# A change to a kernel

A Trainium2 kernel in raw Bass. Each change is traced through the code before it is run; then its result is given, and at the end why.

## The inputs

From the reference program:

~~~python
D_MODEL = 1024
BATCH = 1
SEQ = 256
DEPTH = 2
N_MIXERS = 2
N_MAMBA = (DEPTH + 1) // 2
N_MOBA = DEPTH // 2
SSM_EXPAND = 2
SSM_D_INNER = SSM_EXPAND * D_MODEL
SSM_HEAD_DIM = 64
SSM_HEADS = SSM_D_INNER // SSM_HEAD_DIM
SSM_GROUPS = 8
SSM_HEADS_PER_GROUP = SSM_HEADS // SSM_GROUPS
SSM_STATE = 128
SSM_CONV = 4
SSM_CHUNK = 256
SSM_CONV_DIM = SSM_D_INNER + 2 * SSM_GROUPS * SSM_STATE
SSM_IN_DIM = SSM_D_INNER + SSM_CONV_DIM + SSM_HEADS
ATTN_HEAD_DIM = 64
ATTN_HEADS = D_MODEL // ATTN_HEAD_DIM
MOBA_BLOCK = 256
MOBA_TOPK = 3
MOBA_Q_CHUNK = 16
ALIBI_MAX_BIAS = 8.0
D_FF = 2816
RMS_EPS = 1e-6
N_CONV_LAYERS = (DEPTH + N_MIXERS - 1) // N_MIXERS
N_NSA_LAYERS = DEPTH // N_MIXERS
CONV_WIDTH = 31
N_HEADS = 16
HEAD_DIM = 64
N_KV = 4
GROUP = N_HEADS // N_KV
ROT_DIM = HEAD_DIM // 4
ROPE_THETA = 500000.0
CMP_LEN = 32
CMP_STRIDE = 16
CMP_HIDDEN = 256
SEL_LEN = 64
SEL_TOPK = 16
WINDOW = 512
Q_BLOCK = 128
FFN_CONV_WIDTH = 3
EPS = 1e-6
PROJ_COLS = sum(PROJ_SIZES)
def setup_inputs(seed=0):
    out = dict(first_inputs(seed))
    for name, value in second_inputs(seed + 1).items():
        if name != "x":
            out[name + "_2"] = value
    return out
def setup_inputs(seed=0):
    import zlib
    import numpy as np
    out = dict(_drawn_inputs(seed))
    spreads = {}
    factors = {'ssm_conv_b': 6.036,
     'ssm_d': 4.882,
     'ssm_norm_w': 2.967,
     'conv_b_pw1_2': 3.838,
     'conv_ln_b_2': 4.021,
     'nsa_q_norm_2': 8.0,
     'nsa_kc_norm_2': 8.0,
     'nsa_ks_norm_2': 8.0,
     'nsa_kw_norm_2': 8.0,
     'nsa_pe_k_2': 8.0,
     'ffn_b_dw_2': 4.318}
    for name, (base, spread) in spreads.items():
        noise = np.random.default_rng([zlib.crc32(name.encode()), seed]).standard_normal(out[name].shape)
        drawn = base * np.exp(spread * noise) if base else spread * noise
        out[name] = __import__('jax').numpy.asarray(drawn.astype(out[name].dtype))
    for name, factor in factors.items():
        out[name] = (out[name] * factor).astype(out[name].dtype)
    return out
~~~

## The kernel

This version passes the check below. Parts that the changes do not touch are left out, as marked.

~~~python
from contextlib import ExitStack
import numpy as np
import concourse.bass as bass
from concourse import mybir
F32 = mybir.dt.float32
BF16 = mybir.dt.bfloat16
F32R = mybir.dt.float32r
ALU = mybir.AluOpType
ACT = mybir.ActivationFunctionType
AX_X = mybir.AxisListType.X
P = 128
L = 256
D = 1024
KD = D // P
# ... lines 15 to 17 left out
INNER = 2048
KI = INNER // P
SH = 32
# ... lines 21 to 25 left out
NCMP = 15
EPS = 1e-6
TRI = L + P
# ... lines 29 to 47 left out
for _name, _n in [("norm_g", 6 * KD), ("mod_b", 6 * 24), ("conv_w", 4 * 32), ("conv_b", 32),
                  ("dt_bias", SH), ("a_log", SH), ("ssm_d", KI), ("ssm_norm", KI), ("final_g", KD),
# ... lines 50 to 63 left out
def constants():
# ... lines 65 to 85 left out
    cos, sin, rope = np.ones((P, L)), np.zeros((P, L)), np.zeros((P, P))
# ... lines 87 to 101 left out
        self.eng, self.sem, self.n, self.off = eng, sem, 0, 0
    def link(self, ins, behind=0):
# ... lines 104 to 106 left out
def build(nc, x_in, c_in, vec_in, small_in, con_in, mod_in, w_in, out):
    with ExitStack() as ctx:
        def sb(name, shape, dt=F32):
            return ctx.enter_context(nc.sbuf_tensor(name, shape, dt))
        def sem(name):
            return ctx.enter_context(nc.semaphore(name))
# ... lines 113 to 117 left out
        ones = sb("ones", [P, P])
# ... lines 119 to 122 left out
        H = sb("H", [P, KD, L])
        rstd = sb("rstd", [P, 2 * L])
        rtok = sb("rtok", [P, 2])
# ... lines 126 to 158 left out
        Z = part(0, KI, L)
        XBC = part(KI * L, 2 * KI, L)
        Z_lo = rounded("Z_lo", 0, KI, L)
        Z_hi = rounded("Z_hi", KI * L, KI, L)
        at = 3 * KI * L
        cum_r = rounded("cum_r", at, TRI)
        sel_r = rounded("sel_r", at + TRI, SH)
        id_bf = nc.alloc_sbuf_tensor_at("id_bf", [P, P], BF16, offset=arena_at + 4 * (at + TRI + SH))
        mask_bf = nc.alloc_sbuf_tensor_at("mask_bf", [P, P], BF16, offset=arena_at + 4 * (at + TRI + 3 * SH))
# ... lines 168 to 182 left out
        YBUF = 4
        Yt = H[:, 0:YBUF, :]
        sqz = H[:, YBUF:KD, :]
# ... lines 186 to 215 left out
        V_nsa = part(4096, 2, 512)
        PC = part(5120, 4, L)
        st32 = part(16712, 2, 32)
        sqb = part(16776, 512)
        sq12 = part(19808, 12, L)
        inv_rep = sq12.rearrange("p a t -> p (a t)")
        inv12 = part(19808 + 12 * L, 48)
        rope_g = part(19808 + 12 * L + 48, 3, P)
        kdiag = part(19808 + 12 * L + 48 + 3 * P, P)
        zk2 = part(17888, 16, 60)
        UP = part(0, KD, 30 + L)
        CV = part(2304, KD, L)
        sgb = part(4352, 2, L)
        TAPS = 9
        taps = part(4864, TAPS, L)
        acc = ctx.enter_context(nc.psum_tensor("acc", [P, 4, 512], F32))
        gu = ctx.enter_context(nc.psum_tensor("gu", [P, 4, 512], F32))
        up, stat, misc = gu[:, 0:2, :], gu[:, 2, :], gu[:, 3, :]
        def acc_t(m):
            return acc[:, m // 2, (m % 2) * L:(m % 2 + 1) * L]
        def v1(name, col=0, n=1):
            return vec[:, VEC[name] + col:VEC[name] + col + n]
        def cs(name, a, b):
            return con[:, CON[name] + a:CON[name] + b]
        ident = cs("ident", 0, P)
        vec_landed, con_landed, small_landed, x_landed = (sem(s) for s in (
            "vec_landed", "con_landed", "small_landed", "x_landed"))
        slot_landed = [sem(f"slot_landed{i}") for i in range(RING)]
        mod_landed = [sem(f"mod_landed{i}") for i in range(MRING)]
# ... lines 245 to 251 stand in the diff
        mod_used = sem("mod_used")
        mod_reduced = sem("mod_reduced")
        modvec_ready = sem("modvec_ready")
        setup_done = sem("setup_done")
        c_landed = sem("c_landed")
        cact_ready = sem("cact_ready")
        x_ready = sem("x_ready")
        down_ready = sem("down_ready")
        sq_ready = sem("sq_ready")
        stat_ready = sem("stat_ready")
        rcp_ready = sem("rcp_ready")
        spread_ready = sem("spread_ready")
        root_ready = sem("root_ready")
        xn_ready = sem("xn_ready")
        h_ready = sem("h_ready")
        pair_free = sem("pair_free")
        silu_ready = sem("silu_ready")
        dwc_ready = sem("dwc_ready")
        hi_ready = sem("hi_ready")
        split_ready = sem("split_ready")
        hid_hi_ready = sem("hid_hi_ready")
        hid_ready = sem("hid_ready")
        presum_ready = sem("presum_ready")
        tap_ready = sem("tap_ready")
        tap_added = sem("tap_added")
        raw_ready = sem("raw_ready")
        misc_ready = sem("misc_ready")
        xt_ready = sem("xt_ready")
        misc_used = sem("misc_used")
        aux_v = sem("aux_v")
        aux_s = sem("aux_s")
        bc_ready = sem("bc_ready")
# ... lines 284 to 291 left out
        sqz_ready = sem("sqz_ready")
# ... lines 293 to 372 left out
        def _(pool):
# ... lines 374 to 376 left out
                    pool.dma_start(mring[:, n % MRING, :, :], mod_in[MOD_ORDER[n]]).then_inc(late_landed[n % MRING], 16)
            def attention(units, base, Pb, out=None):
                def low(j):
                    pool.wait_ge(ohi_ready, base["o"] + j + 1)
                    pool.tensor_tensor(O_lo[:, j, :], O[:, j, :], O_hi[:, j, :].bitcast(F32), ALU.subtract).then_inc(h_ready, 1)
                units = list(units)
                per = len(units) // KD
                for u in range(len(units) + 1):
                    if u < len(units):
                        b = u % PBUF
                        pool.wait_ge(norm_ready, base["u"] + u + 1)
                        for tt, (c0, c1) in enumerate(((0, P), (P, TRI))):
                            ins = pool.tensor_tensor(Pb[b][:, :, c0:c1], Pb[b][:, :, c0:c1],
                                                     psum_[:, b, tt, :].unsqueeze(2).to_broadcast([P, 2, c1 - c0]),
                                                     ALU.mult)
                        ins.then_inc(p_ready, 1)
                    t = u - LAG - 3
                    if t >= 0 and (t + 1) % per == 0:
                        low(t // per)
                for j in range((len(units) - LAG - 2) // per, KD):
                    low(j)
            def ssm(n0):
                pool.wait_ge(con_landed, 16)
                pool.wait_ge(slot_done, n0)
                pool.tensor_tensor(sel_r[:, :], ident[:, 0:SH], ident[:, SH:2 * SH], ALU.add)
                pool.tensor_copy(id_bf[:, :], ident)
                pool.tensor_copy(mask_bf[:, :], cs("mask_sq", 0, P)).then_inc(sel_ready, 1)
                load_mods(2 * MSLOTS + MRING, 2 * MSLOTS + 8 + MRING)
                for m in range(KI):
# ... lines 406 to 414 stand in the diff
                    pool.wait_ge(sq_ready, SQ_AT[name] + m + 1)
                    if m >= 2:
                        pool.wait_ge(sq_added, 7 * i + m - 1)
                    pool.tensor_tensor(sqr[:, 0, :], sqr[:, 0, :], sqr[:, square_at(m), :], ALU.add).then_inc(sq_added, 1)
                pool.wait_ge(row_ready, i + 1)
                folded = [s + 6 * it for it in range(ROUNDS - 1) for s in FOLD_AT] if name in FOLDS else []
                done = 0
                for f in range(NF):
                    pool.wait_ge(pair_free, FREE_AT[name] + f + 1)
                    both = cp[:, f % 2, :, 0:L]
                    pool.tensor_tensor(both, both, row.unsqueeze(1).to_broadcast([P, 2, L]), ALU.mult).then_inc(scaled_ready, 1)
                    while done < len(folded) and slot_of(f) >= folded[done] + 2:
                        n = FOLDS[name] + MRING + done
                        load_mods(n, n + 1)
                        done += 1
                assert done == len(folded)
            load_mods(GATE_SLOT, GATE_SLOT + MRING)
            ffn("ffn0")
            load_mods(2 * MSLOTS - 4 + MRING, 2 * MSLOTS + MRING)
            ssm(AT_SLOT["ssm"])
            load_mods(2 * MSLOTS + 8 + MRING, 3 * MSLOTS + MRING)
            ffn("ffn1")
            ffn("ffn2")
            load_mods(5 * MSLOTS + MRING, NMOD * MSLOTS)
            attention(pairs_moba(), UNITS["moba"], Pb_moba)
            ffn("ffn3")
            for i, m in enumerate(CONV_POOL):
                pool.wait_ge(tap_ready, 31 * i + 1)
                for tap in range(1, 31):
                    n = 30 * i + tap - 1
                    pool.wait_ge(tap_ready, 31 * i + tap + 1)
                    pool.tensor_tensor(CV[:, m, :], CV[:, m, :], taps[:, n % (TAPS - 1), :], ALU.add).then_inc(tap_added, 1)
# ... lines 447 to 451 left out
        def _(pe):
            state = dict(h=0, free=0, sq=0, misc=0, split=0, hid=0, rcp=0, presum=0, conv=0)
# ... lines 454 to 457 left out
            def sum_tiles(src, n, presum=True):
# ... lines 459 to 461 left out
                for m in range(n):
# ... lines 463 to 467 left out
                    for tt in range(2):
                        ins = mm(stat[:, tt:tt + 1], src[:, m, tt * P:(tt + 1) * P], ones[:, 0:1],
                                 start=(m == 0 and tt == 0), stop=(m == n - 1), skip_group_check=True)
                ins.then_inc(stat_ready, 1)
                spread_root()
            def spread_root(bank=stat):
                state["rcp"] += 1
                pe.wait_ge(rcp_ready, state["rcp"])
                for tt in range(2):
                    ins = mm(bank[:, L + tt * P:L + (tt + 1) * P], rtok[:, tt:tt + 1].to_broadcast([P, P]), ident,
                             start=(tt == 0), stop=True, skip_group_check=True)
                ins.then_inc(spread_ready, 1)
# ... lines 480 to 496 left out
            def ffn(name):
# ... lines 498 to 517 left out
                def square_sums():
                    state["sq"] += KD
                    pe.wait_ge(sq_added, 7 * (i + 1))
                    for tt in range(2):
                        ins = mm(acc[:, 3, tt:tt + 1], sqr[:, 0, tt * P:(tt + 1) * P], ones[:, 0:1], start=(tt == 0),
                                 stop=True, skip_group_check=True)
                    ins.then_inc(stat_ready, 1)
                def clear():
                    for b in range(4):
                        if b == 3:
                            pe.wait_ge(row_ready, i + 1)
                        mm(acc[:, b, :], zeros[:, 0:P], zeros[:, 0:1].to_broadcast([P, 512]), start=True, stop=True,
# ... lines 530 to 543 left out
                square_sums()
# ... lines 545 to 585 left out
            def ssm(n0):
# ... lines 587 to 616 left out
                mm(misc[:, c0 + P:c0 + L], dta[:, 1, :], tri1, start=False, stop=True, skip_group_check=True)
                mm(misc[:, c0 + L:c0 + TRI], dta[:, 0, :], tri0[:, P:L], start=True, stop=False, skip_group_check=True)
                misc_step(mm(misc[:, c0 + L:c0 + TRI], dta[:, 1, :], tri1, start=False, stop=True, skip_group_check=True))
                with pe.Fori(0, 3) as it:
                    for n in range(RING, 2 * RING):
                        pair_of(n, it)
                state["free"] += 24
                state["split"] += 25
                pe.wait_ge(sel_ready, 1)
                pe.wait_ge(misc_used, 2)
                pe.wait_ge(pair_free, state["free"])
                def transpose_x(n):
                    if n >= 1:
                        pe.wait_ge(xt_used, n)
                    for tt in range(2):
                        for e in range(2):
                            ins = pe.transpose(misc[:, (2 * tt + e) * P:(2 * tt + e + 1) * P],
                                               XBC[:, 2 * n + e, tt * P:(tt + 1) * P], ident)
                    ins.then_inc(xt_ready, 1)
                def y(j):
                    pe.wait_ge(w_ready, j + 1)
                    if j >= 2:
                        pe.wait_ge(y_free, j - 1)
                    dst = [up[e * HD:(e + 1) * HD, j % 2, 0:L] for e in range(2)]
                    for e in range(2):
                        h = 2 * j + e
                        mm(dst[e], XT[:, 0, h * HD:(h + 1) * HD], Wd[:, j % WBUF, e, 0:L], start=True, stop=False,
                           skip_group_check=True)
                    for e in range(2):
                        h = 2 * j + e
# ... lines 647 to 659 stand in the diff
                        if j % 2 == 0:
                            if g >= 2:
                                pe.wait_ge(w_ready, 2 * (g - 1))
                            Bg, Cg = XBC[:, KI + g, :], XBC[:, KI + GRP + g, :]
                            mm(acc[:, 2 + g % 2, 0:L], Bg[:, 0:P], Cg, start=True, stop=True, skip_group_check=True)
                            mm(acc[:, 2 + g % 2, L:TRI], Bg[:, P:L], Cg[:, P:L], start=False, stop=True,
                               skip_group_check=True).then_inc(cb_ready, 1)
                        for h in (2 * j, 2 * j + 1):
                            if h >= 2:
                                pe.wait_ge(exp_ready, h - 1)
# ... lines 670 to 687 stand in the diff
                    for k in range(KI):
                        if m == 0:
                            state["h"] += 1
                            pe.wait_ge(h_ready, state["h"])
                        ins = three(acc_t(m), buffer_of(n0, 24 + m), slice(k * P, (k + 1) * P), Z_hi[:, k, :],
# ... lines 693 to 698 stand in the diff
                    pe.wait_ge(pair_free, state["free"] - 1)
                    w = landed(n0 + j)
                    for k in range(KD):
                        for tt in range(2):
                            ins = mm(up[:, state["free"] % 2, tt * L:(tt + 1) * L], H[:, k, tt * P:(tt + 1) * P],
                                     w[:, k * L:(k + 1) * L], start=(k == 0 and tt == 0), stop=(k == KD - 1),
                                     skip_group_check=True)
                    ins.then_inc(slot_done, 1)
                    state["free"] += 1
            def pairs(n0, count):
                for j in range(count):
                    if j >= 2:
                        pe.wait_ge(pair_free, state["free"] - 1)
                    pair(n0 + j, up[:, state["free"] % 2, :], H, first=(j == 0))
                    state["free"] += 1
            def attention(units, base, Pb, out=None):
                units = list(units)
                n = len(units)
                both = ((0, slice(0, HD)), (1, slice(HD, P)))
                for u in range(n + LAG + 1):
                    if u < n:
                        a = units[u]
                        if u >= 1:
                            pe.wait_ge(mask_done, base["u"] + u)
                        for e, rows in both:
                            mm(acc[:, e, 0:P], a["q"][rows, a["tile"], 0:P], a["k"][rows, a["kt"], 0:P], start=True,
                               stop=True, skip_group_check=True)
                        for e, rows in both:
                            ins = mm(acc[:, e, P:TRI], a["q"][rows, a["tile"], P:L], a["k"][rows, a["kt"], :],
# ... lines 728 to 792 left out
            def sum_tiles_plain(src):
                for i, m in enumerate(CONV_ORDER):
# ... lines 795 to 799 left out
                    ins = mm(stat[:, 0:L], ones[:, :], src[:, m, :], start=(i == 0), stop=(i == KD - 1),
                             skip_group_check=True)
                ins.then_inc(stat_ready, 1)
# ... lines 803 to 807 left out
            def nsa(n0):
                qk = [(0, Q), (2, Q), (4, Q), (6, Q), (0, KS), (0, KW)]
                f0 = state["free"]
                def rotate(j):
# ... lines 812 to 820 left out
                    for i in (2 * j, 2 * j + 1):
                        for tt in range(2):
                            c = 4 * i + 2 * tt
                            ins = mm(stat[:, c:c + 2], sq12[:, i, tt * P:(tt + 1) * P], cs("block", 0, P)[:, 0:P:HD],
                                     start=(c == 0), stop=True, skip_group_check=True)
                    if j == 5:
                        ins.then_inc(stat_ready, 1)
# ... lines 828 to 882 left out
                hidden(0, 0, stat)
                hidden(0, 1, stat)
# ... lines 885 to 941 left out
        def _(act):
            state = dict(x=0, h=0, xn=0, stat=0, free=0, hid=0, silu=0, dwc=0, misc=0, aux_v=0, mod=0, spread=0)
            order = Chain(act, s_done)
            def root(width, bank=stat):
                state["stat"] += 1
                state["spread"] += 1
                act.wait_ge(stat_ready, state["stat"])
                act.activation(rtok[:, :], bank[:, 0:2], ACT.Sqrt, scale=1.0 / width,
                               bias=eps[:, 0:1]).then_inc(root_ready, 1)
            def norm(scale, shift=None, mod=False, dest=H, own=False, parts=False, hi=None):
# ... lines 952 to 958 left out
                root(D)
# ... lines 960 to 1003 left out
            def ffn(n0, conv=False):
                width = L if conv else LS
                high(n0, 2)
                def after(s, it):
# ... lines 1008 to 1015 left out
                    if s == 0:
                        root(D, acc[:, 3, :])
                    if s + 3 + 6 * (it if isinstance(it, int) else 0) < FSLOTS:
                        high(n0, s + 3, it)
                    if s == 0:
                        act.wait_ge(spread_ready, state["spread"])
# ... lines 1022 to 1049 left out
            def ssm(n0):
# ... lines 1051 to 1056 left out
                        ins = act.activation(XBC[:, c, :], up[:, s % 2, t * L:(t + 1) * L], ACT.Identity,
                                             scale=v1("conv_w", 96 + c), bias=v1("conv_b", c))
                    ins.then_inc(lead_ready, 1)
                def silu(s):
                    act.wait_ge(pair_free, f0 + s + 1)
                    act.activation(XBC[:, 2 * s:2 * s + 2, :], XBC[:, 2 * s:2 * s + 2, :], ACT.Silu).then_inc(silu_ready, 1)
                aux_wait()
                act.activation(e, e, ACT.Exp).then_inc(aux_s, 1)
                act.activation(negA, v1("a_log", 0, SH), ACT.Exp).then_inc(aux_s, 1)
                act.wait_ge(aux_s, 2)
                act.activation(lnu, e, ACT.Ln, bias=ones[:, 0:1]).then_inc(aux_s, 1)
                for s in range(24):
                    if s < 16:
                        lead(s)
                    else:
                        if s == 16:
                            silu(15)
                        act.wait_ge(slot_done, n0 + s + 1)
                        act.activation(Z[:, 2 * (s - 16):2 * (s - 16) + 2, :], up[:, s % 2, :].rearrange("p (a t) -> p a t", a=2),
                                       ACT.Silu).then_inc(pair_free, 1)
                    if s < 23:
                        high(n0, s + 2)
                    if 1 <= s <= 15:
                        silu(s - 1)
                    if s == RING:
                        act.wait_ge(misc_ready, 2)
                        act.activation(cum_r[:, :], misc[:, 2 * SH:2 * SH + TRI], ACT.Copy).then_inc(aux_s, 1)
                state["free"] += 24
                state["silu"] += 16
                def high_z(m):
# ... lines 1087 to 1092 stand in the diff
                    for e in range(2):
                        h = 2 * j + e
                        act.wait_ge(bc_ready, h + 1)
                        act.activation(Wd[:, j % WBUF, e, 0:L], acc[:, h % 2, 0:L], ACT.Exp, bias=nacT[:, 0, h:h + 1])
                        act.activation(Wd[:, j % WBUF, e, L:TRI], acc[:, h % 2, L:TRI], ACT.Exp,
                                       bias=nacT[:, 1, h:h + 1]).then_inc(exp_ready, 1)
                    if j >= 4:
                        high_z(j - 4)
                for m in range(KI - 4, KI):
                    high_z(m)
                act.wait_ge(y_done, KI)
                high(n0, 25)
                high(n0, 26)
                root(INNER)
                for s in range(27, 32):
                    high(n0, s)
            def attention(units, base, Pb, out=None):
                n = len(list(units))
                per = n // KD
                def high_out(j):
                    act.wait_ge(o_taken, base["o"] + j + 1)
                    act.activation(O_hi[:, j, :], O[:, j, :], ACT.Copy).then_inc(ohi_ready, 1)
                for u in range(n + LAG):
                    if u >= LAG:
                        t = u - LAG
                        act.wait_ge(t_done, base["u"] + t + 1)
                        if t >= 2:
                            act.wait_ge(o_done, base["u"] + t - 1)
                        act.activation(PT[:, t % 2, :, :], acc[:, 2:4, 0:TRI], ACT.Copy).then_inc(pt_ready, 1)
                    if u < n:
                        act.wait_ge(max_ready, base["u"] + u + 1)
                        b = u % PBUF
                        for e in range(2):
                            for tt, (c0, c1) in enumerate(((0, P), (P, TRI))):
                                ins = act.activation(Pb[b][:, e, c0:c1], Pb[b][:, e, c0:c1], ACT.Exp,
# ... lines 1128 to 1152 left out
            def conformer(n0):
# ... lines 1154 to 1179 left out
                state["stat"] += 1
# ... lines 1181 to 1183 left out
                root(D)
# ... lines 1185 to 1190 left out
            def head_root(n):
                state["misc"] += 1
                act.wait_ge(misc_ready, state["misc"])
                act.activation(rstd[:, 0:n], misc[:, 0:n], ACT.Sqrt, scale=1.0 / HD,
                               bias=eps[:, 0:1]).then_inc(root_ready, 1)
            def nsa(n0):
# ... lines 1197 to 1201 left out
                for j in range(8):
# ... lines 1203 to 1206 left out
                    if j == 6:
                        state["stat"] += 1
                        act.wait_ge(stat_ready, state["stat"])
                        act.activation(inv12, stat[:, 0:48], ACT.Sqrt, scale=1.0 / HD,
                                       bias=eps[:, 0:1]).then_inc(root_ready, 1)
# ... lines 1212 to 1217 left out
                act.activation(hc, stat[:, 0:120], ACT.Silu).then_inc(h_ready, 1)
# ... lines 1219 to 1226 left out
                act.activation(pc, pc, ACT.Exp).then_inc(aux_s, 1)
# ... lines 1228 to 1252 left out
            state["h"] += KI
# ... lines 1254 to 1268 left out
        def _(dve):
            state = dict(root=0, free=0, silu=0, misc=0, mod=0, down=0, aux_s=3, split=0, hid=0, raw=0, rcp=0, sq=0,
# ... lines 1271 to 1274 left out
            def low(n0, s, it=0):
                n, b = n0 + s, buffer_of(n0, s)
                dve.wait_ge(hi_ready, state["split"] + s + 1 + it * 6)
                dve.tensor_tensor(w_lo[b][:, :], ring[:, n % RING, :], w_hi[b][:, :].bitcast(F32),
                                  ALU.subtract).then_inc(split_ready, 1)
# ... lines 1280 to 1293 left out
            def add_square(m):
# ... lines 1295 to 1297 left out
                ins = dve.tensor_tensor(H[:, 0, :], H[:, 0, :], H[:, m, :], ALU.add)
# ... lines 1299 to 1303 left out
            def inverse_root():
                state["root"] += 1
                dve.wait_ge(root_ready, state["root"])
                dve.reciprocal(rtok[:, :], rtok[:, :]).then_inc(rcp_ready, 1)
                state["rcp"] += 1
                dve.wait_ge(spread_ready, state["rcp"])
            def mod_vectors(mod, half, shifted=False):
                state["mod"] += 1
                if mod == 0:
                    link(dve.tensor_tensor(modv[:, 0:16], modraw[:, 0, 0:16], v1("mod_b", 0, 16), ALU.add))
                else:
                    dve.wait_ge(mod_used, MSLOTS * (mod + 1))
                    dve.tensor_tensor(modv[:, :], modraw[:, mod % 2, :], v1("mod_b", mod * 24, 24),
                                      ALU.add).then_inc(mod_reduced, 1)
                    dve.wait_ge(mod_reduced, mod + 1)
                    link(dve.tensor_scalar(gate[:, mod % 2, :], modv[:, 16:24], half, None, ALU.mult))
                dve.scalar_tensor_tensor(out=modsc[:, :], in0=modv[:, 8:16], scalar=1.0,
                                         in1=v1("norm_g", mod * KD, KD), op0=ALU.add,
                                         op1=ALU.mult).then_inc(modvec_ready, 1)
                if shifted:
                    shift = modv[:, 0:KD].unsqueeze(2).to_broadcast([P, KD, LS - L])
# ... lines 1325 to 1337 left out
            def norm(mod=None, half=1.0, parts=False, gain=None, col=0, own=False, hi=None):
# ... lines 1339 to 1343 left out
                inverse_root()
                if mod is not None:
                    dve.wait_ge(modvec_ready, state["mod"])
                if not parts:
                    for m in range(KD):
                        dve.tensor_tensor(H[:, m, :], X[:, m, :], stat[:, L:2 * L], ALU.mult).then_inc(xn_ready, 1)
                    return
                def scaled(m):
                    sc = v1(gain, col + m) if gain else modsc[:, m:m + 1]
                    dve.scalar_tensor_tensor(out=H[:, m, :], in0=X[:, m, :], scalar=sc, in1=stat[:, L:2 * L],
# ... lines 1354 to 1356 left out
                for m in range(KD):
# ... lines 1358 to 1361 left out
                    else:
                        ins = dve.scalar_tensor_tensor(out=H_lo[:, m, :], in0=H[:, m, :], scalar=modv[:, m:m + 1],
                                                       in1=hi[:, m, :].bitcast(F32), op0=ALU.add, op1=ALU.subtract)
# ... lines 1365 to 1367 left out
            def update(m, how):
                if isinstance(how, int):
                    ins = dve.scalar_tensor_tensor(out=X[:, m, :], in0=acc_t(m), scalar=gate[:, how, m:m + 1],
                                                   in1=X[:, m, :], op0=ALU.mult, op1=ALU.add)
                elif how == "bias":
                    ins = dve.scalar_tensor_tensor(out=X[:, m, :], in0=acc_t(m), scalar=v1("b_pw2", m),
                                                   in1=X[:, m, :], op0=ALU.add, op1=ALU.add)
                else:
                    ins = dve.tensor_tensor(X[:, m, :], acc_t(m), X[:, m, :], ALU.add)
                ins.then_inc(x_ready, 1)
            def update_ffn(n0, how, then=None, square=True, enter=None):
                if n0 == 0:
                    dve.wait_ge(mod_used, 2 * MSLOTS)
                    dve.tensor_tensor(modv[:, 16:24], modraw[:, 0, 16:24], v1("mod_b", 16, 8), ALU.add).then_inc(mod_reduced, 1)
# ... lines 1382 to 1390 left out
                if then is not None:
                    low(then, 0)
                    if enter is None:
                        low(then, 1)
                for m in range(KD):
# ... lines 1396 to 1404 left out
                    elif m >= 2 and square:
                        add_square(m - 2)
                if enter is not None:
                    low(then, 1)
                    state["sq"] += KD
            def update_slots(n0, per, how, then, scale):
                for m in range(KD):
                    if m % 2 == 0:
                        if m == 4:
                            low(then, 0)
# ... lines 1415 to 1419 left out
                low(then, 1)
                state["sq"] += KD
            def ffn(n0, i=None, then=None, mod=None, how=None, enter=None):
                low(n0, 2)
                links = 0 if i is None else 8
                def after(s, it):
                    f = hidden_tile(s)
                    if s == 0:
                        state["root"] += 1
                        dve.wait_ge(root_ready, state["root"])
                        dve.reciprocal(rtok[:, :], rtok[:, :]).then_inc(rcp_ready, 1)
                        state["rcp"] += 1
                    if f is not None:
                        o, a, b = act_buf[:, f % 2, :], cp[:, f % 2, 0, 0:L], cp[:, f % 2, 1, 0:L]
                        if i is not None:
# ... lines 1435 to 1442 left out
                            link(dve.tensor_scalar(o, a, w[2], col("ffn_db", i * NF), ALU.mult, ALU.add))
                            link(dve.scalar_tensor_tensor(out=o[:, 1:L], in0=a[:, 0:L - 1], scalar=w[1],
                                                          in1=o[:, 1:L], op0=ALU.mult, op1=ALU.add))
                            dve.scalar_tensor_tensor(out=o[:, 2:L], in0=a[:, 0:L - 2], scalar=w[0], in1=o[:, 2:L],
                                                     op0=ALU.mult, op1=ALU.add).then_inc(dwc_ready, 1)
                    if s + 3 + 6 * (it if isinstance(it, int) else 0) < FSLOTS:
                        low(n0, s + 3, it)
                    if f is not None:
# ... lines 1451 to 1453 left out
                        else:
                            ins = dve.scalar_tensor_tensor(out=o, in0=b, scalar=cp[:, f % 2, 1, L:L + 1], in1=o,
                                                           op0=ALU.add, op1=ALU.mult)
# ... lines 1457 to 1481 left out
                update_ffn(n0, how, then, square=i != 1, enter=enter)
# ... lines 1483 to 1485 left out
            def ssm(n0):
# ... lines 1487 to 1489 left out
                def heads(a):
                    return a.unsqueeze(1).to_broadcast([P, 2, SH])
                link(dve.tensor_tensor(v, misc[:, 0:2 * SH].rearrange("p (a h) -> p a h", a=2),
                                       heads(v1("dt_bias", 0, SH)), ALU.add))
# ... lines 1494 to 1496 left out
                link(dve.tensor_scalar(u, e, 1.0, -1.0, ALU.add, ALU.add))
# ... lines 1498 to 1500 left out
                link(dve.reciprocal(u, u))
                link(dve.tensor_tensor(lnu, lnu, u, ALU.mult))
                link(dve.tensor_tensor(lnu, lnu, e, ALU.add))
                dt4 = dt.unsqueeze(2).to_broadcast([P, 2, 4, SH])
                negA4 = negA.unsqueeze(1).unsqueeze(1).to_broadcast([P, 2, 4, SH])
                link(dve.scalar_tensor_tensor(out=dt, in0=v, scalar=0.0, in1=lnu, op0=ALU.max, op1=ALU.add))
                link(dve.tensor_scalar(negA, negA, -1.0, None, ALU.mult))
                dve.tensor_tensor(dta.rearrange("p a (r h) -> p a r h", r=4), dt4, negA4, ALU.mult).then_inc(misc_used, 1)
                for s in range(24):
                    if s < 16:
                        dve.wait_ge(lead_ready, s + 1)
                        for tap in range(1, 4):
                            for t in range(2):
                                c = 2 * s + t
                                o = XBC[:, c, tap:L]
                                ins = dve.scalar_tensor_tensor(out=o, in0=up[:, s % 2, t * L:(t + 1) * L - tap],
                                                               scalar=v1("conv_w", (3 - tap) * 32 + c), in1=o,
                                                               op0=ALU.mult, op1=ALU.add)
# ... lines 1519 to 1524 left out
                    if s + 2 <= 24:
                        low(n0, s + 2)
# ... lines 1527 to 1535 left out
                def weights(j):
# ... lines 1537 to 1539 left out
                    cb = acc[:, 2 + (j // 2) % 2, 0:TRI].unsqueeze(1).to_broadcast([P, 2, TRI])
                    dve.tensor_tensor(Wd[:, j % WBUF, :, :], Wd[:, j % WBUF, :, :], cb, ALU.mult).then_inc(w_ready, 1)
                def scale_x(n):
                    dve.wait_ge(xt_ready, n + 1)
                    dve.tensor_tensor(
                        XT[:, :, n * L:(n + 1) * L].rearrange("p a (h c) -> p a h c", c=HD),
                        misc[:, :].rearrange("p (a h c) -> p a h c", a=2, c=HD),
                        dtT[:, 0:2, 4 * n:4 * n + 4].unsqueeze(3).to_broadcast([P, 2, 4, HD]),
                        ALU.mult).then_inc(xt_used, 1)
                def skip(m):
                    dve.wait_ge(y_done, m + 1)
                    if m >= YBUF:
                        dve.wait_ge(zg_ready, m - YBUF + 1)
                    dve.scalar_tensor_tensor(out=Yt[:, m % YBUF, :], in0=XBC[:, m, :], scalar=v1("ssm_d", m),
                                             in1=up[:, m % 2, 0:L], op0=ALU.mult, op1=ALU.add).then_inc(y_free, 1)
                def low_z(m):
                    dve.wait_ge(sqz_ready, m + 1)
                    dve.wait_ge(zhi_ready, m + 1)
                    dve.scalar_tensor_tensor(out=Z_lo[:, m, :], in0=Z[:, m, :], scalar=v1("ssm_norm", m),
                                             in1=Z_hi[:, m, :].bitcast(F32), op0=ALU.mult,
                                             op1=ALU.subtract).then_inc(h_ready, 1)
                for j in range(KI + 2):
                    if j < KI:
                        if j % 2 == 0:
                            scale_x(j // 2)
                        weights(j)
                    if j >= 2:
                        skip(j - 2)
                    if j >= 5:
                        low_z(j - 5)
                for m in range(KI - 3, KI):
# ... lines 1571 to 1581 stand in the diff
                        if m == 4:
                            mod_vectors(2, 0.5, shifted=True)
                        dve.wait_ge(slot_done, n0 + 24 + m + 2)
                    link(dve.tensor_tensor(acc_t(m), acc_t(m), row, ALU.mult))
                    update(m, 1)
                    if m < 4:
                        fold(2, 8 + m)
                    if m == 5:
                        state["split"] += 32
                        low(AT_SLOT["ffn1"], 0)
                        low_x(range(6), mod_scale)
                low_x((6, 7), mod_scale)
                low(AT_SLOT["ffn1"], 1)
                state["sq"] += KD
            def attention(units, base, Pb, out=None):
                units = list(units)
                n = len(units)
                def normalise(t):
                    a, b = units[t], t % PBUF
                    dve.wait_ge(pexp_ready, base["u"] + t + 1)
                    ins = dve.reciprocal(psum_[:, b], psum_[:, b])
                    if a["gate"] is not None:
                        link(ins)
                        c = a["gate"]
                        ins = dve.tensor_tensor(psum_[:, b], psum_[:, b], gates[:, :, c:c + 4 * NB + 1:4 * NB], ALU.mult)
                    ins.then_inc(norm_ready, 1)
                def take(t):
                    a = units[t]
                    if a["last"]:
                        dve.wait_ge(o_done, base["u"] + t + 1)
                        dve.tensor_copy(O[:, a["tile"], :], up[:, a["tile"] % 2, 0:L]).then_inc(o_taken, 1)
                for u in range(n + LAG + 2):
                    if u < n:
# ... lines 1615 to 1618 left out
                        if a["slope"] is not None:
                            for e in range(2):
                                ins = dve.scalar_tensor_tensor(out=Pb[b][:, e, :], in0=cs("dist", 0, TRI),
                                                               scalar=a["slope"][e], in1=acc[:, e, 0:TRI], op0=ALU.mult,
                                                               op1=ALU.add)
                        else:
                            ins = dve.tensor_tensor(Pb[b], acc[:, 0:2, 0:TRI],
                                                    cs("mask_qk", 0, TRI).unsqueeze(1).to_broadcast([P, 2, TRI]), ALU.add)
# ... lines 1627 to 1635 left out
                    if n <= u < n + 3 and out is not None:
                        low(out, 14 + u - n)
            def moba(n0):
                for s in range(2, 15):
                    low(n0, s)
# ... lines 1641 to 1644 left out
                low(n0, 15)
# ... lines 1646 to 1648 left out
            def conformer(n0):
                link(dve.memset(UP[:, :, 0:30], 0.0))
                free0 = state["free"]
                def glu():
# ... lines 1653 to 1655 left out
                    dve.scalar_tensor_tensor(out=UP[:, m, 30:30 + L], in0=up[:, state["free"] % 2, 0:L],
                                             scalar=v1("b_pw1", m), in1=sgb[:, m % 2, :], op0=ALU.add,
# ... lines 1658 to 1661 left out
                for m in CONV_DVE:
                    for tap in range(31):
# ... lines 1664 to 1668 left out
                        if tap == 0:
                            dve.wait_ge(pair_free, free0 + m + 1)
                            ins = dve.tensor_scalar(part_sum, UP[:, m, 0:L], v1("w_dw", m), v1("b_dw", m), ALU.mult,
                                                    ALU.add)
# ... lines 1673 to 1677 left out
                        else:
                            ins = dve.scalar_tensor_tensor(out=part_sum, in0=UP[:, m, tap:tap + L],
                                                           scalar=v1("w_dw", tap * KD + m), in1=part_sum,
                                                           op0=ALU.mult, op1=ALU.add)
# ... lines 1682 to 1685 left out
                    dve.tensor_tensor(CV[:, m, :], CV[:, m, :], odd, ALU.add).then_inc(h_ready, 1)
                state["stat"] = UNITS["stat_at_conf"] + 1
                dve.wait_ge(stat_ready, state["stat"])
                link(dve.tensor_scalar(rstd[:, L:2 * L], stat[:, 0:L], 1.0 / D, None, ALU.mult))
# ... lines 1690 to 1693 left out
                inverse_root()
                for m in range(KD):
                    dve.tensor_tensor(CV[:, m, :], CV[:, m, :], stat[:, L:2 * L], ALU.mult).then_inc(xn_ready, 1)
                update_slots(n0 + 8, 2, "bias", AT_SLOT["cffn0"], ffn_gain(0))
            def nsa(n0):
# ... lines 1699 to 1704 left out
                cos = cs("cos", 0, L).unsqueeze(1).to_broadcast([P, 2, L])
                sin = cs("sin", 0, L).unsqueeze(1).to_broadcast([P, 2, L])
# ... lines 1707 to 1709 left out
                for j in range(6):
# ... lines 1711 to 1720 left out
                    dve.tensor_tensor(dst, dst, rot, ALU.add).then_inc(misc_used, 1)
                state["root"] += 1
                dve.wait_ge(root_ready, state["root"])
                link(dve.reciprocal(inv12, inv12))
                for j in range(6):
                    dve.tensor_scalar(inv_rep[:, 8 * j * HD:8 * (j + 1) * HD].rearrange("p (c d) -> p c d", c=8),
                                      inv12[:, 8 * j:8 * j + 8].unsqueeze(2).to_broadcast([P, 8, HD]),
# ... lines 1728 to 1738 left out
                def blocks(c, pe_name, z):
                    dve.wait_ge(pick_ready, c + 1)
                    z4 = z.rearrange("p l (g n) -> p l g n", g=4)
                    for g in range(4):
                        for par in range(2):
# ... lines 1744 to 1746 left out
                            pe_b = v1(pe_name, 0, 16)[rows].unsqueeze(2).to_broadcast([HD, 16, NCMP])
                            ins = dve.tensor_tensor(z4[rows, :, g, :], tok, pe_b, ALU.add)
# ... lines 1749 to 1763 left out
                for m in range(2):
                    for g in range(4):
                        ins = dve.tensor_copy(hr[:, m, g, :, 0:NCMP],
                                              hc[:, m, g, :].unsqueeze(1).to_broadcast([P, 4, NCMP]))
                ins.then_inc(h_ready, 1)
                state["root"] += 1
                dve.wait_ge(root_ready, state["root"])
                link(dve.reciprocal(rstd[:, 0:30], rstd[:, 0:30]))
# ... lines 1772 to 1785 left out
                for tt in range(2):
                    add = cs("cmp_add", tt * 32, tt * 32 + NCMP).unsqueeze(1).unsqueeze(1).to_broadcast([P, 2, 4, NCMP])
                    for half in range(2):
                        link(dve.tensor_tensor(
                            p3[:, tt].rearrange("p (a b r) n -> p a b r n", a=2, b=2)[:, :, half, :, 0:NCMP],
                            acc[:, tt, :].rearrange("p (a r b n) -> p a r b n", a=2, r=4, b=2)[:, :, :, half, 0:NCMP],
                            add, ALU.add))
                    link(dve.tensor_reduce(st32[:, 0, tt * AH:(tt + 1) * AH], p3[:, tt, :, 0:NCMP], AX_X, ALU.max))
                    ins = dve.tensor_tensor(
                        p3[:, tt, :, 0:NCMP], p3[:, tt, :, 0:NCMP],
                        st32[:, 0, tt * AH:(tt + 1) * AH].unsqueeze(2).to_broadcast([P, AH, NCMP]), ALU.subtract)
# ... lines 1797 to 1801 left out
                for tt in range(2):
                    one = cs("cmp_one", tt * 32, tt * 32 + 32).unsqueeze(1).to_broadcast([P, AH, 32])
                    link(dve.tensor_tensor(p3[:, tt], p3[:, tt], one, ALU.mult))
                    link(dve.tensor_reduce(st32[:, 0, tt * AH:(tt + 1) * AH], p3[:, tt], AX_X, ALU.add))
                link(dve.tensor_scalar(st32[:, 0, :], st32[:, 0, :], 1e-30, None, ALU.max))
                link(dve.reciprocal(st32[:, 0, :], st32[:, 0, :]))
# ... lines 1808 to 1810 left out
                for tt in range(2):
                    ins = dve.tensor_tensor(
                        p3[:, tt], p3[:, tt],
                        st32[:, 0, tt * AH:(tt + 1) * AH].unsqueeze(2).to_broadcast([P, AH, 32]), ALU.mult)
# ... lines 1815 to 1821 left out
                low(n0, 17)
                state["split"] += 18
                update_slots(n0 + 14, 2, "plain", AT_SLOT["cffn1"], ffn_gain(1))
            dve.memset(ones[:, :], 1.0).then_inc(setup_done, 1)
# ... lines 1826 to 1834 left out
            low(0, 0)
            low_x(range(KD), mod_scale)
            low(0, 1)
# ... lines 1838 to 1854 left out
UNITS = {
# ... lines 1856 to 1859 left out
    "h_at_conf": 9 * KD + KI,
# ... lines 1861 to 1944 left out
~~~

## The check

Each version is built for the chip and then run in the instruction-level simulator with its race detector on. The run must end, and the outputs must be finite and agree with the reference within bounds. A version can fail by a data race, a semaphore race, a deadlock, NaN or inf, wrong values, a read of memory that it has not written, or a refusal by the build. The simulator fills memory that was never written with NaN and refuses most reads of bytes that still belong to an earlier tile. The race detector takes semaphore waits and drains, with what follows from them, as order. Queue order serves between TensorE's matmuls and transposes, except in the row-tile case below; on another engine it does not order a compute instruction's write after an earlier compute instruction's read, whatever the distance. It also counts as data races, when nothing orders them, two engines on one PSUM bank and 32-partition quadrant, reads included; two matmuls from different row tiles of one tiling mode into one bank and quadrant; and two Pool instructions in which different Q7 cores both read or both write the same 16 partitions, the cores being counted from each operand's start partition. A wait on an engine's compute instruction covers its earlier compute instructions. Most reads of SBUF or PSUM bytes last written under another tensor's name are refused, padding included.

## Change 1, to the kernel above

~~~diff
--- before.py
+++ after.py
@@ -245,7 +245,7 @@
         late_landed = [sem(f"late_landed{i}") for i in range(MRING)]
         slot_done = sem("slot_done")
         lead_ready = sem("lead_ready")
-        sqz_used = sem("sqz_used")
+        sqz_added = sem("sqz_added")
         zhi_ready = sem("zhi_ready")
         o_taken = sem("o_taken")
         ohi_ready = sem("ohi_ready")
@@ -406,9 +406,13 @@
                     pool.wait_ge(y_free, m + 1)
                     pool.tensor_tensor(Z[:, m, :], Z[:, m, :], Yt[:, m % YBUF, :], ALU.mult).then_inc(zg_ready, 1)
                     pool.wait_ge(zg_ready, m + 1)
-                    if m >= KD - YBUF:
-                        pool.wait_ge(sqz_used, m - (KD - YBUF) + 1)
-                    pool.tensor_tensor(sqz[:, m % (KD - YBUF), :], Z[:, m, :], Z[:, m, :], ALU.mult).then_inc(sqz_ready, 1)
+                    square = sqz[:, 0 if m == 0 else 1 + m % 2, :]
+                    pool.tensor_tensor(square, Z[:, m, :], Z[:, m, :], ALU.mult).then_inc(sqz_ready, 1)
+                    if m:
+                        pool.wait_ge(sqz_ready, m + 1)
+                        if m >= 2:
+                            pool.wait_ge(sqz_added, m - 1)
+                        pool.tensor_tensor(sqz[:, 0, :], sqz[:, 0, :], square, ALU.add).then_inc(sqz_added, 1)
             def ffn(name):
                 i = FFNS.index(name)
                 for m in range(1, KD):
@@ -647,13 +651,6 @@
                         ins = mm(dst[e][:, P:L], XT[:, 1, h * HD:(h + 1) * HD], Wd[:, j % WBUF, e, L:TRI], start=False,
                                  stop=True, skip_group_check=True)
                     ins.then_inc(y_done, 1)
-                SUM_LAG = 5
-                def square_sums(m):
-                    pe.wait_ge(sqz_ready, m + 1)
-                    for tt in range(2):
-                        ins = mm(stat[:, tt:tt + 1], sqz[:, m % (KD - YBUF), tt * P:(tt + 1) * P], ones[:, 0:1],
-                                 start=(m == 0 and tt == 0), stop=(m == KI - 1), skip_group_check=True)
-                    ins.then_inc(sqz_used if m < KI - 1 else stat_ready, 1)
                 for j in range(KI + 2):
                     if j < KI:
                         g = j // 2
@@ -670,18 +667,13 @@
                             bc = acc[:, h % 2, 0:TRI]
                             mm(bc, sel_r[:, h:h + 1].to_broadcast([P, P]), cum_r[:, :], start=True, stop=False,
                                skip_group_check=True)
-                            for c in (0, L):
-                                ins = mm(bc[:, c:c + P], id_bf[:, :], mask_bf[:, :], start=False, stop=True,
-                                         skip_group_check=True)
-                            ins.then_inc(bc_ready, 1)
+                            diag = bc.rearrange("p (a t) -> p a t", a=3)[:, 0:3:2, :]
+                            mm(diag, id_bf[:, :], mask_bf[:, :].unsqueeze(1).to_broadcast([P, 2, P]), start=False,
+                               stop=True, skip_group_check=True).then_inc(bc_ready, 1)
                         if j % 2 == 0:
                             transpose_x(j // 2)
                     if j >= 2:
                         y(j - 2)
-                    if j >= SUM_LAG:
-                        square_sums(j - SUM_LAG)
-                for m in range(KI + 2 - SUM_LAG, KI):
-                    square_sums(m)
                 for m in range(KD):
                     state["split"] += 1
                     pe.wait_ge(split_ready, state["split"])
@@ -693,6 +685,12 @@
                                     Z_lo[:, k, :], start=(k == 0 and m % 2 == 0), stop=(k == KI - 1))
                     ins.then_inc(slot_done, 1)
                     if m == 0:
+                        pe.wait_ge(sqz_added, KI - 1)
+                        for tt in range(2):
+                            ins = mm(stat[:, tt:tt + 1], sqz[:, 0, tt * P:(tt + 1) * P], ones[:, 0:1], start=(tt == 0),
+                                     stop=True, skip_group_check=True)
+                        ins.then_inc(stat_ready, 1)
+                    if m == 1:
                         spread_root()
             def value_pairs(n0, count):
                 for j in range(count):
@@ -1087,6 +1085,7 @@
                     act.wait_ge(zg_ready, m + 1)
                     act.activation(Z_hi[:, m, :], Z[:, m, :], ACT.Copy, scale=v1("ssm_norm", m)).then_inc(zhi_ready, 1)
                 act.wait_ge(misc_used, 2)
+                act.activation(rtok[:, :], ones[:, 0:2], ACT.Exp)
                 for j in range(KI):
                     if j >= WBUF:
                         act.wait_ge(y_done, j - WBUF + 1)
@@ -1571,11 +1570,16 @@
                     low_z(m)
                 low(n0, 25)
                 low(n0, 26)
-                inverse_root()
+                state["root"] += 1
+                dve.wait_ge(root_ready, state["root"])
+                dve.reciprocal(rtok[:, :], rtok[:, :]).then_inc(rcp_ready, 1)
+                low(n0, 27)
+                state["rcp"] += 1
+                dve.wait_ge(spread_ready, state["rcp"])
                 link(dve.tensor_copy(row, stat[:, L:2 * L]))
                 for m in range(KD):
                     if m % 2 == 0:
-                        if m < 6:
+                        if 0 < m < 6:
                             low(n0, 27 + m)
                             if 28 + m < 32:
                                 low(n0, 28 + m)
~~~

### Trace

1. Hunks in order.
 - Names: `sqz_used` goes and `sqz_added` comes.
 - Pool: squares go to `sqz` tile 0 (m=0) or 1 + m%2, then are added into tile 0.
 - PE: `square_sums` and its calls are removed from the head-pair loop.
 - PE: the two mask matmuls become one, over a strided PSUM view `diag`.
 - PE: one ones-matmul pair on `stat` at m=0 of the output loop, with `spread_root()` moved to m=1.
 - ACT: a dummy Exp writes `rtok`.
 - DVE: `inverse_root()` is opened up, `low(n0, 27)` is placed inside it, and the loop guard `m < 6` becomes `0 < m < 6`.

2. Pool tiles by hand.
 - m=0 squares into tile 0, and `sqz_ready` is 1.
 - m=1 squares into tile 2, waits `sqz_ready` 2 (covering tile 0 as well), and adds. `sqz_added` is 1.
 - m=2 squares into tile 1, waits `sqz_ready` 3 and `sqz_added` 1, and adds. `sqz_added` is 2.
 - m=3 squares into tile 2 again. Can the add of m=1 still be reading it? The wait `sqz_added` 1 at m=2 already stands before this square, so it cannot.
 - m=15 squares into tile 2, last read by add 13, which was waited for at m=14. It then waits `sqz_added` 14, and its add makes 15.
 - Each access stays on the same partitions for each core, and read after write is covered by waits.

3. Do the other users of `sqz_ready` still hold? It rises once per m, as before. `low_z(m)` waits m+1 before writing `Z_lo[:, m]`, which lies at the arena offset of Z. The square, the only late Pool read of Z[m], is covered by that wait.

4. The PE reduction waits `pe.wait_ge(sqz_added, KI - 1)`, which is 15, and 15 adds exist. The fp32 `sqz[:, 0, ...]` operand is final then. The first matmul has start=True on column 0. The second has start=False on column 1, whose bits the first has cleared, so it overwrites. The removed calls took the `sqz_ready` waits with them. The one new wait stands behind all of them, since each add follows its square.

5. The `diag` view: `bc` has 384 columns, split into 3 by 128, and 0:3:2 selects columns 0:128 and 256:384. These are the same ranges as `for c in (0, L)`. The moving operand is [P, 2, P], 256 columns in all, in one bank. The step between blocks is an element step along the partition, which the Trainium skill's SBUF page allows for later dimensions. Accumulation lands on bits set by the preceding start=True matmul. This closes.

6. The dummy Exp reads `ones[:, 0:2]`, written at setup, and writes `rtok`. Can PE still be reading `rtok` from the earlier norm? DVE waited `spread_ready` in `inverse_root` before its later `misc_used` increments, and ACT waits `misc_used` 2 first. The next ACT write, `root(INNER)`, comes after `y_done` 16, and `y_done` depends on exponentials later on ACT than the dummy. The reciprocal waits `root_ready`. All are ordered.

7. Order around the root. PE slot 24 runs, then the stat matmuls, with `stat_ready` going up. ACT takes the root. DVE waits `root_ready` and does the reciprocal, raising `rcp_ready`. Next comes `low(n0, 27)`, which waits for the high part of slot 27, issued on ACT just after the root. Meanwhile PE does slot 25, whose low part was issued before the root wait, and then `spread_root()`. If the high of 27 needs an earlier slot done, slots 24 and 25 finish without it. The buffer waits inside `high` are left out, but nothing printed makes a cycle here.

8. Which low parts does DVE now issue? Before the change:
 - before the loop: 25 and 26;
 - m=0: 27 and 28;
 - m=2: 29 and 30;
 - m=4: 31, since 28 + 4 is not below 32.
 With slot 24 from the earlier loop (`s + 2 <= 24`), slots 24 to 31 are complete.
 After the change:
 - before the loop: 25, 26, 27;
 - m=0: nothing, because `0 < m < 6` also guards the inner `low(n0, 28 + m)`;
 - m=2: 29 and 30;
 - m=4: 31.
 Is 28 issued elsewhere? The hunk covers old lines 1571 to 1581 wholly, and the listing then resumes with `if m == 4:`. The calls up to the head loop stop at 24, and the lines after it name only `low(AT_SLOT["ffn1"], ...)`. No printed line issues 28.

9. What does the missing call do? `low` writes `w_lo[b]` and raises `split_ready` by 1. Slot 28 is read by PE at m=4 through `three(acc_t(m), buffer_of(n0, 24 + m), ...)`, after `state["split"] += 1` and `pe.wait_ge(split_ready, state["split"])`. The low half for that slot is never made, and the buffer holds an older slot's low half. This alone would leave a small but finite error.

10. Follow the count. PE still adds one for each of its 8 output slots, while `split_ready` now gets 7 increments from slots 24 to 31. `state["split"] += 32` on DVE moves the `hi_ready` target only and gives no increment. Taking the plain count, slot 31 waits for 32 with only 31 given. The next increment is `low(AT_SLOT["ffn1"], 0)` at DVE m=5, so PE passes late. PE's `state["split"] += 25` before the loop looks one high against that count; the lines that square it (587 to 616) are left out. If slot 24 really waits for 26, slot 31 waits for two increments beyond its own phase. The second is `low(AT_SLOT["ffn1"], 1)`, which stands after DVE's m=6 wait `slot_done` n0 + 32. That would be a cycle at once.

11. On the milder reading the deficit of one persists. Every later PE wait on `split_ready` needs one low more than its own slot, and the semaphore is cumulative. Phases that look ahead absorb it. In the last phase there is no following slot to supply it, so the last weight slot waits for a count that never comes. Either way a PE wait is never met.

12. Could a race come earlier? The shifted waits are later than the right ones. `low(29)` waits `hi_ready` for slot 29, and so covers the high half of 28. PE therefore sees no unordered `w_hi` or `w_lo` write.

13. Weighing. The Pool sum, the strided mask matmul and the dummy Exp all close. The guard `0 < m < 6` drops the split of slot 28 on every schedule. It leaves stale low weights and one missing `split_ready` increment. The missing increment stops the run before outputs can be compared, so a hang is forecast ahead of wrong values.

Verdict before the run: it deadlocks (chance of passing: 3 in 100).

### Result

The version deadlocked.

~~~text
DeadlockException: Deadlock detected!
simulate(): machine quiescent with 22 timeline(s) still parked — deadlock:
  core 0 I-11496: parked on SemWait { wait: SyncWait { sync_type: semaphore, id: 129, ant_name: Some("down_ready"), wait_mode: sem_ge_imm, wait_value: Some(10), wait_reg: None }, receive_overhead_ns: 7 }
  core 0 I-13022: parked on SemWait { wait: SyncWait { sync_type: semaphore, id: 116, ant_name: Some("slot_done"), wait_mode: sem_ge_reg, wait_value: None, wait_reg: Some("SP_tmp_159") }, receive_overhead_ns: 0 }
  core 0 I-5409: parked on SemWait { wait: SyncWait { sync_type: semaphore, id: 141, ant_name: Some("split_ready"), wait_mode: sem_ge_imm, wait_value: Some(181), wait_reg: None }, receive_overhead_ns: 12 }
  core 0 I-718: parked on SemWait { wait: SyncWait { sync_type: semaphore, id: 145, ant_name: Some("tap_ready"), wait_mode: sem_ge_imm, wait_value: Some(1), wait_reg: None }, receive_overhead_ns: 8 }
  core 0 I-9095: parked on SemWait { wait: SyncWait { sync_type: semaphore, id: 128, ant_name: Some("x_ready"), wait_mode: sem_ge_imm, wait_value: Some(41), wait_reg: None }, receive_overhead_ns: 8 }
[cut]
~~~

## Trying a fix

Steps 8 to 11 found it: `if 0 < m < 6:` also drops `low(n0, 28)`. PE's `split_ready` wait for 181 fits step 11's milder reading, one increment short. DVE's wait for `down_ready` 10 and Pool's for `tap_ready` 1 are likely consequences. Only `low(n0, 27 + m)` needs the nonzero guard.

~~~diff
--- before.py
+++ after.py
@@ -1580,6 +1580,7 @@
                 for m in range(KD):
                     if m % 2 == 0:
-                        if 0 < m < 6:
-                            low(n0, 27 + m)
+                        if m < 6:
+                            if m > 0:
+                                low(n0, 27 + m)
                             if 28 + m < 32:
                                 low(n0, 28 + m)
~~~

DVE now issues 27 inside the root sequence, 28 at m=0, 29 and 30 at m=2, and 31 at m=4: each once and in order, so `split_ready` regains its count. The high part of 28 likely needs slot 25 done, which PE finishes before `spread_root()`, so no cycle appears. The remaining risk is a fault in the Pool sums, the mask view or the dummy Exp that the deadlock hid; their waits close by hand. Chance of passing: 90 in 100.

The patched version passed the check.

The run confirms that restoring `low(n0, 28)` at m=0 ends the deadlock, and that the Pool sums, the mask view and the dummy Exp pass beside it, none of them tested alone; the patched version was not run on a chip. It cures the fault: both the increment and the low half of slot 28 return. Nothing of the change is given up. That the high part of 28 needs slot 25 done is a guess at left-out lines.

## Why change 1 failed

The deciding rule is a count in the code: each `low` gives one `split_ready` increment, and PE waits for one more at each of its eight output slots on a cumulative semaphore. Before change 1, the single guard `if m < 6:` let m=0 issue both 27 and 28, which kept supply and demand equal. A chip would hang too (not run): the Trainium skill's page on debugging hangs lists unsatisfiable semaphore waits as a cause.

The trace in hindsight. The forecast was right. Step 8 decided it by listing the low parts before and after, and step 10 turned the missing call into a missing increment. Step 11 misplaces the stop: it says the last phase, but the run stopped before the conformer's taps were fed, with the `cffn0`, `nsa` and `cffn1` weights still to come. Step 10's count, one high because of `state["split"] += 25`, and the cycle inside the output loop that step 10 itself drew from it rested on left-out lines, and that cycle did not happen. The message shows this: the printed wait for `tap_ready` 1 is Pool's first in the conformer part, and it stands behind Pool's `pair_free` waits of `ffn("ffn3")`, so the SSM output loop had been passed. Step 11's claim that phases which look ahead absorb the deficit agrees with that; which weight slot starved cannot be read from the printed lines. Step 7 left the waits inside `high` open. The patched version keeps the Pool sum, the strided mask matmul, the dummy Exp and the moved root, so those doubts are settled for the simulator only.

To carry over. When one call is hoisted out of a guarded loop and the guard is narrowed to skip it, list every call under that guard for the skipped trip, and count the increments against the consumer's cumulative waits.
